# A change to a kernel

A Trainium2 kernel in raw Bass. Each change is traced through the code before it is run; then its result is given, and at the end why.

## The inputs

From the reference program:

~~~python
D_MODEL = 1024
BATCH = 1
SEQ = 256
DEPTH = 2
CHUNK = 64
N_MIXERS = 2
POOL_WINDOWS = (2, 4, 8, 16)
N_POOL_GROUPS = len(POOL_WINDOWS)
POOL_GROUP_DIM = D_MODEL // N_POOL_GROUPS
HEAD_DIM = 64
N_HEADS = D_MODEL // HEAD_DIM
Q_BLOCK = 128
D_FF_DENSE = ((8 * D_MODEL // 3 + 127) // 128) * 128
N_EXPERTS = 8
TOP_K = 2
D_FF_EXPERT = 7 * D_MODEL // 2
RMS_EPS = 1e-6
N_POOL_LAYERS = (DEPTH + 1) // 2
N_ATTN_LAYERS = DEPTH // 2
N_DENSE_LAYERS = (DEPTH + 1) // 2
N_MOE_LAYERS = DEPTH // 2
NEG_INF = -1e30
kernel_name = "hybrid_pool_fox_moe_trunk"
_drawn_inputs = setup_inputs
def setup_inputs(seed: int = 0) -> dict:
    key = jax.random.key(seed)
    ks = jax.random.split(key, 16)
    D, H = D_MODEL, N_HEADS
    def nrm(k, shape, fan_in):
        return jax.random.normal(k, shape, jnp.float32) * (fan_in ** -0.5)
    x = jax.random.normal(ks[0], (BATCH, SEQ, D), jnp.float32)
    norm_g = 1.0 + 0.05 * jax.random.normal(ks[1], (DEPTH, 4, D), jnp.float32)
    pool_w = nrm(ks[2], (N_POOL_LAYERS, N_POOL_GROUPS, POOL_GROUP_DIM, POOL_GROUP_DIM), POOL_GROUP_DIM)
    pool_scale = 1.0 + 0.1 * jax.random.normal(ks[3], (N_POOL_LAYERS, D), jnp.float32)
    attn_w_in = nrm(ks[4], (N_ATTN_LAYERS, D, 3 * D + H), D)
    attn_b_f = 3.0 + 0.5 * jax.random.normal(ks[5], (N_ATTN_LAYERS, H), jnp.float32)
    attn_w_out = nrm(ks[6], (N_ATTN_LAYERS, D, D), D)
    ffn_w_gate = nrm(ks[7], (N_DENSE_LAYERS, D, D_FF_DENSE), D)
    ffn_w_up = nrm(ks[8], (N_DENSE_LAYERS, D, D_FF_DENSE), D)
    ffn_w_down = nrm(ks[9], (N_DENSE_LAYERS, D_FF_DENSE, D), D_FF_DENSE)
    moe_w_router = nrm(ks[10], (N_MOE_LAYERS, D, N_EXPERTS), D)
    moe_w_gate = nrm(ks[11], (N_MOE_LAYERS, N_EXPERTS, D, D_FF_EXPERT), D)
    moe_w_up = nrm(ks[12], (N_MOE_LAYERS, N_EXPERTS, D, D_FF_EXPERT), D)
    moe_w_down = nrm(ks[13], (N_MOE_LAYERS, N_EXPERTS, D_FF_EXPERT, D), D_FF_EXPERT)
    return {"x": x, "norm_g": norm_g, "pool_w": pool_w, "pool_scale": pool_scale,
            "attn_w_in": attn_w_in, "attn_b_f": attn_b_f, "attn_w_out": attn_w_out,
            "ffn_w_gate": ffn_w_gate, "ffn_w_up": ffn_w_up, "ffn_w_down": ffn_w_down,
            "moe_w_router": moe_w_router, "moe_w_gate": moe_w_gate,
            "moe_w_up": moe_w_up, "moe_w_down": moe_w_down}
def setup_inputs(seed=0):
    import zlib
    import numpy as np
    out = dict(_drawn_inputs(seed))
    spreads = {}
    factors = {}
    for name, (base, spread) in spreads.items():
        noise = np.random.default_rng([zlib.crc32(name.encode()), seed]).standard_normal(out[name].shape)
        drawn = base * np.exp(spread * noise) if base else spread * noise
        out[name] = __import__('jax').numpy.asarray(drawn.astype(out[name].dtype))
    for name, factor in factors.items():
        out[name] = (out[name] * factor).astype(out[name].dtype)
    return out
~~~

## The kernel

This version passes the check below. Parts that the changes do not touch are left out, as marked.

~~~python
from contextlib import ExitStack
import numpy as np
import concourse.bass as bass
from concourse import mybir
P = 128
D = 1024
KB = D // P
T = 256
TB = T // P
HALF = 512
POOL_WINDOWS = (2, 4, 8, 16)
POOL_G = len(POOL_WINDOWS)
H = 16
HD = D // H
LO_ROW = 64
# ... lines 16 to 21 stand in the diff
EPS = 1e-6
NEG_INF = -1e30
UNIT = 2048
RAW_SLOTS = 10
EXTRA_SLOTS = 4
SPLIT_SLOTS = 3
FFN_U0 = 1
V_U0 = FFN_U0 + 3 * N_FG
QK_U0 = V_U0 + 4
OUT_U0 = QK_U0 + H // 2
MOE_U0 = OUT_U0 + 4
ROUND_UNITS = 6 * N_EG
# ... lines 34 to 38 left out
ELEMENTWISE = N_EG + N_BG
# ... lines 40 to 45 left out
C_IDENT = 0
C_ONES = 128
C_TRIS = 256
# ... lines 49 to 52 left out
WARM = (32, 30, 10, 8, 28, 8)
# ... lines 54 to 57 left out
    for tb in range(TB):
        for i, to in enumerate((sel, sel2)):
# ... lines 60 to 62 left out
    for tb in range(TB):
# ... lines 64 to 69 left out
    for tb in range(TB):
# ... lines 71 to 78 left out
def trunk(nc, x_d, norm_g, pool_w, pool_scale, w_in, b_f, w_out, ffn_gate, ffn_up, ffn_down,
# ... lines 80 to 87 left out
    with ExitStack() as ctx:
        def sb(name, shape, dt=f32):
            return ctx.enter_context(nc.sbuf_tensor(name, shape, dt))
        def sem(name):
            return ctx.enter_context(nc.semaphore(name))
        with nc.sbuf_tensor("raw_lo", [P, RAW_SLOTS, UNIT], f32r) as raw_lo:
            pass
        raw = sb("raw", [P, RAW_SLOTS, UNIT])
        w_hi = sb("w_hi", [P, SPLIT_SLOTS, UNIT], f32r)
        x = sb("x", [P, TB, D])
        xn = sb("xn", [P, TB, D])
        h_hi = sb("h_hi", [P, KB, T], f32r)
        h_lo = sb("h_lo", [P, KB, T], f32r)
        with nc.sbuf_tensor("o_hi", [P, KB, T], f32r) as o_hi:
            pass
        y = sb("y", [P, TB, D])
        with nc.sbuf_tensor("gain", [P, 2, D], f32) as gain:
# ... lines 105 to 112 left out
        silu = sb("silu", [P, HALF])
        act = sb("act", [P, HALF])
        with nc.sbuf_tensor("aT_b2", [P, HALF], f32) as aT_b2:
            pass
        aT_hi = sb("aT_hi", [P, HALF], f32r)
        aT_lo = sb("aT_lo", [P, HALF], f32r)
        with nc.sbuf_tensor("small_w", [P, KB, H + E], f32) as small_w:
# ... lines 120 to 123 left out
        wf2 = sb("wf2", [P, KB, 2 * H], f32r)
        wr2 = sb("wr2", [P, KB, 2 * E], f32r)
        bf = sb("bf", [H, 1])
        with nc.sbuf_tensor("bands", [P, POOL_G, 3 * P], f32) as bands, \
                nc.sbuf_tensor("scale", [P, D], f32) as scale:
            pass
# ... lines 130 to 135 stand in the diff
            fz = sa("fz", [H, T])
            fe = sa("fe", [H, T])
            fl = sa("fl", [H, T])
            ncT = sa("ncT", [H, T])
            ncT2 = sa("ncT2", [LO_ROW + H, T], f32r)
            mx = sa("mx", [P, H // 2, 4])
# ... lines 142 to 150 stand in the diff
        gselT = sb("gselT", [P, T])
        sel2 = sb("sel2", [P, TB, P])
# ... lines 153 to 161 left out
        over = sb("over", [P, TB, E])
# ... lines 163 to 168 left out
        order = sb("order", [P, 8])
# ... lines 170 to 173 left out
        with nc.sbuf_tensor("raw_extra_lo", [P, EXTRA_SLOTS, UNIT], f32r) as raw_extra_lo:
            pass
        raw_extra = sb("raw_extra", [P, EXTRA_SLOTS, UNIT])
        bank = [ctx.enter_context(nc.psum_tensor(f"bank{i}", [P, HALF], f32)) for i in range(8)]
        ident = consts[:, C_IDENT:C_IDENT + P]
# ... lines 179 to 184 stand in the diff
            return bank[(3, 5, 6, 7)[2 * tb + half]][:, :]
        raw_in = [sem(f"raw_in{i}") for i in range(RAW_SLOTS + EXTRA_SLOTS)]
        hi_ready = sem("hi_ready")
        lo_ready = sem("lo_ready")
        unit_used = sem("unit_used")
# ... lines 190 to 205 left out
        h_lo_done = sem("h_lo_done")
        y0_psum = sem("y0_psum")
        y_done = sem("y_done")
# ... lines 209 to 211 left out
        silu_done = sem("silu_done")
        act_done = sem("act_done")
        aT_psum = sem("aT_psum")
        aT_hi_done = sem("aT_hi_done")
        aT_lo_done = sem("aT_lo_done")
        small_hi = sem("small_hi")
        small_lo = sem("small_lo")
        f_psum = sem("f_psum")
# ... lines 220 to 227 left out
        mx_done = sem("mx_done")
# ... lines 229 to 234 left out
        o_lo_done = sem("o_lo_done")
# ... lines 236 to 251 left out
        ye_act = sem("ye_act")
        ye_dve = sem("ye_dve")
# ... lines 254 to 259 stand in the diff
        for u in range(MOE_U0):
            on_slot[u % RAW_SLOTS] += 32 if QK_U0 <= u < OUT_U0 else 16
            landed.append(on_slot[u % RAW_SLOTS])
        def moe_slot(j):
            place = EXPERT_RING[j % ROUND_UNITS]
            return (MOE_U0 + place) % RAW_SLOTS if place < RAW_SLOTS else place
        def moe_landed(p, j):
            s, places = moe_slot(j), [moe_slot(i) for i in range(ROUND_UNITS)]
            here = 16 * places.count(s)
            before = on_slot[s] if s < RAW_SLOTS else 0
# ... lines 270 to 273 left out
        def raw_slot(s):
            return raw[:, s, :] if s < RAW_SLOTS else raw_extra[:, s - RAW_SLOTS, :]
# ... lines 276 to 287 stand in the diff
            return (0, 8, 20, 32)[s]
# ... lines 289 to 310 left out
        def sq_at(n, tb):
            if n == 0:
                return tb + 1
# ... lines 314 to 321 stand in the diff
        def blocks_of(slot, n):
            return slot.rearrange("p (b n) -> p b n", n=n)
        def part(t, s, n):
            return blocks_of(t[:, s, :], n)
        def input_part(t, phase, b):
# ... lines 327 to 334 stand in the diff
            def rows(w, first, blocks, col, n):
                return w[first * P:(first + blocks) * P, col:col + n].rearrange("(b p) n -> p b n", p=P)
            def load(u, src, n):
                if u >= RAW_SLOTS:
                    sp.wait_ge(unit_used, u - RAW_SLOTS + 1)
                sp.dma_start(part(raw, u % RAW_SLOTS, n), src).then_inc(raw_in[u % RAW_SLOTS], 16)
# ... lines 341 to 345 left out
            sp.dma_start(scale[:, :], pool_scale.to_broadcast([P, D])).then_inc(scale_in, 16)
            sp.dma_start(gain[:, 1, :], norm_g[0, 1:2, :].to_broadcast([P, D])).then_inc(gain_first[1], 16)
# ... lines 348 to 350 left out
            sp.dma_start(small_w[:, :, 0:H],
                         w_in[0, :, 3 * D:3 * D + H].rearrange("(k p) n -> p k n", p=P)).then_inc(small_in, 16)
# ... lines 353 to 366 stand in the diff
                u = QK_U0 + j
                sp.wait_ge(unit_used, u - RAW_SLOTS + 1)
                for i in range(2):
                    sp.dma_start(part(raw, u % RAW_SLOTS, T)[:, :, i * P:(i + 1) * P],
                                 rows(w_in[0], 0, KB, i * D + j * P, P)).then_inc(raw_in[u % RAW_SLOTS], 16)
# ... lines 372 to 375 left out
            def raw_free(p, j):
                pair, at = divmod(j, 2 * ROUND_UNITS)
# ... lines 378 to 429 left out
            for tb in range(TB):
                for half in range(2):
                    cols = slice(half * HALF, (half + 1) * HALF)
                    sp.wait_ge(x_done, 2 * 3 + 2 * tb + half + 1)
                    sp.dma_start(out_d[0, tb * P:(tb + 1) * P, cols], x[:, tb, cols]).then_inc(out_in, 16)
# ... lines 435 to 448 stand in the diff
                nc.scalar.activation(xn[:, tb, :], x[:, tb, :], ACT.Square,
                                     accum_out=sums[:, n, tb, 0:1]).then_inc(sq_done, 1)
            def post_squares(n, tb, source, ready, squared, after=None):
                sc.wait_ge(*ready)
                for half in range(2):
                    if half == 1 and after is not None:
                        sc.wait_ge(yg_done, after)
                    nc.scalar.activation(squared(tb, half), source(tb, half), ACT.Square,
                                         accum_out=sums[:, n, tb, half:half + 1]).then_inc(sq_done, 1)
            def in_xn(tb, half):
# ... lines 459 to 480 left out
            input_hi(1, [1])
# ... lines 482 to 523 stand in the diff
            nc.scalar.activation(fl[:, :], fe[:, :], ACT.Ln, bias=1.0).then_inc(fl_done, 1)
# ... lines 525 to 531 stand in the diff
            def pT_copy(j):
                for i in range(2):
# ... lines 534 to 536 left out
                    nc.scalar.activation(pT[:, i, :], bank[4 + i][:, 0:3 * P], ACT.Copy).then_inc(pT_done, 1)
# ... lines 538 to 540 left out
            for j in range(H // 2):
# ... lines 542 to 549 left out
                for i in range(2):
                    for b in range(TB):
                        sc.wait_ge(mx_done, 2 * j + i + 1)
# ... lines 553 to 564 stand in the diff
            input_hi(3, [0])
# ... lines 566 to 573 left out
            def he_hi(p, ahead=0):
                for i in range(2):
                    sc.wait_ge(he_psum, p * 3 + (3 * ahead + i + 1))
                    nc.scalar.activation(h_hi[:, 4 * i:4 * i + 4, 0:P], bank_blocks(3, 6 + i),
                                         ACT.Copy).then_inc(he_hi_done, 1)
            he_hi(0)
            hi(MOE_U0 + 3)
            sc.wait_ge(pairs_done, 1)
# ... lines 582 to 588 stand in the diff
                    return p * ROUND_UNITS + (MOE_U0 + j + 1)
                q0 = p * ELEMENTWISE + N_FG
# ... lines 591 to 595 left out
                def silu_halves(s):
                    for h in range(halves_a(s)):
                        sc.wait_ge(unit_used, used(last_gate(s)))
                        sc.wait_ge(act_done, q0 + (2 * s - 1 + h if s else 0))
                        nc.scalar.activation(silu_a[h][:, :], bank[gate_bank[h]][:, :], ACT.Silu).then_inc(silu_done, 1)
                def aT_high_a(s, h):
                    if h == 1:
# ... lines 603 to 609 stand in the diff
                    hi_to(min(before_transpose(s) + 2, ROUND_UNITS - 1))
                    aT_high_a(s, 0)
                    if s == 1:
                        sc.wait_ge(gT_psum, p * 2 + 1)
                        nc.scalar.activation(gselT[:, :], bank[3][:, 0:T], ACT.Copy).then_inc(gT_done, 1)
# ... lines 615 to 649 left out
        def _(ve):
            steps = [0]
            def link(ins):
# ... lines 653 to 664 stand in the diff
                ve.wait_ge(sq_done, sq_at(n, first + blocks - 1))
# ... lines 666 to 695 left out
            def scale_bank(n, tb, to, source, ready, beside):
                gain_landed(n)
                if beside:
                    ve.wait_ge(*ready)
                else:
                    ve.wait_ge(sq_done, sq_at(n, tb))
                for half in (1, 0):
                    cols = slice(half * HALF, (half + 1) * HALF)
                    if beside and half == 0:
                        ve.wait_ge(sq_done, sq_at(n, tb) - 1)
                    nc.vector.tensor_tensor(to[:, tb, cols], source(tb, half), gain[:, n % 2, cols],
                                            ALU.mult).then_inc(yg_done, 1)
                yg[0] += 2
# ... lines 709 to 711 left out
            def input_lo(phase, blocks=range(TB)):
                for b in [2 * tb + i for tb in blocks for i in range(2)]:
                    ve.wait_ge(h_hi_done, 4 * phase + b + 1)
                    nc.vector.tensor_tensor(input_part(h_lo, phase, b), bank_blocks(phase, b),
                                            input_part(h_hi, phase, b).bitcast(f32),
                                            ALU.subtract).then_inc(h_lo_done, 1)
# ... lines 718 to 753 left out
            input_lo(1, [1])
            for i, (wide, at, n) in enumerate(((wf2, 0, H), (wr2, H, E))):
# ... lines 756 to 804 stand in the diff
            ve.wait_ge(fl_done, 1)
            link(nc.vector.tensor_tensor(fz[:, :], fz[:, :], fl[:, :], ALU.add))
            nc.vector.tensor_tensor_scan(ncT[:, :], fz[:, :], fz[:, :], 0.0, ALU.add, ALU.bypass).then_inc(dve, 1)
# ... lines 808 to 819 left out
            for j in range(H // 2):
# ... lines 821 to 839 left out
                for i in range(2):
                    ve.wait_ge(exp_done, 4 * j + 2 * i + 2)
                    link(nc.vector.reciprocal(rden[:, j, 2 * i:2 * i + 2], den[:, j, 2 * i:2 * i + 2]))
                    for b in range(TB):
# ... lines 844 to 854 stand in the diff
            nc.vector.tensor_scalar(tie, iota8, -1.0, float(E), ALU.mult, ALU.add)
            link(nc.vector.tensor_scalar(first, iota8, 0.0, float(2 * T * E), ALU.is_equal, ALU.mult))
# ... lines 857 to 958 left out
            ve.wait_ge(pairs_done, 1)
# ... lines 960 to 966 stand in the diff
                    for tb in range(TB):
                        for half in range(2):
                            cols = slice(half * HALF, (half + 1) * HALF)
                            ve.wait_ge(sc_psum, scattered + (2 * tb + half + 1))
                            nc.vector.tensor_tensor(y[:, tb, cols], y[:, tb, cols], bank[4 + 2 * tb + half][:, :],
                                                    ALU.add).then_inc(acc_done, 1)
                q0 = p * ELEMENTWISE + N_FG
# ... lines 974 to 1037 left out
        def _(pe):
            mm = nc.tensor.matmul
            def three(out, a_hi, a_lo, b_hi, b_lo, first, last):
                mm(out, a_hi, b_hi, start=first, stop=False)
                mm(out, a_hi, b_lo, start=False, stop=False)
                return mm(out, a_lo, b_hi, start=False, stop=last)
            def keep_warm(n, source=ident, to=bank[0]):
# ... lines 1045 to 1059 stand in the diff
                for k in range(KB):
                    step = three(to, wide[:, k, 0:n], wide[:, k, n:2 * n], h_hi[:, k, :], h_lo[:, k, :],
                                 k == 0, k == KB - 1)
                return step
# ... lines 1064 to 1093 left out
            def ffn_in(u, to, blocks=range(TB)):
                hi, lo = weights(u, FG)
                for tb in blocks:
                    tok = slice(tb * P, (tb + 1) * P)
                    for k in range(KB):
                        step = three(to[:, tb * FG:(tb + 1) * FG], h_hi[:, k, tok], h_lo[:, k, tok],
# ... lines 1100 to 1155 stand in the diff
                    pe.wait_ge(p_done, 2 * j + i + 1)
                    if j > 0:
                        pe.wait_ge(pT_done, 2 * (j - 1) + i + 1)
                    for c in range(3):
                        step = nc.tensor.transpose(bank[4 + i][:, c * P:(c + 1) * P], logit[:, i, c * P:(c + 1) * P],
                                                   ident)
                    step.then_inc(pT_psum, 1)
            def head_outputs(j):
                if j > 0:
                    pe.wait_ge(o_lo_done, j)
                for i in range(2):
                    pe.wait_ge(pT_done, 2 * j + i + 1)
                    c = (2 * j + i) * HD
                    to = bank[6][i * HD:(i + 1) * HD, :]
                    mm(to[:, 0:T], v[:, 0, c:c + HD], pT[:, i, 0:T], start=True, stop=False)
                    step = mm(to[:, P:T], v[:, 1, c:c + HD], pT[:, i, T:3 * P], start=False, stop=True)
                step.then_inc(o_psum, 1)
            for j in range(H // 2):
# ... lines 1174 to 1192 left out
                for b in range(TB):
# ... lines 1194 to 1197 left out
                    for i in range(2):
                        step = mm(logits(i, b), head_row[:, 2 * j + i, :], ncT2[:, 0:(b + 1) * P], start=False,
                                  stop=True)
                        if b == TB - 1:
# ... lines 1202 to 1224 stand in the diff
            input_transposed(3, 1)
            pe.wait_ge(h_lo_done, 4 * 4)
            three_t(bank[4][0:E, 0:T], wr2, E).then_inc(lgT_psum, 1)
# ... lines 1228 to 1233 left out
            ones, before = consts[:, C_ONES:C_ONES + P], consts[:, C_TRIS:C_TRIS + P]
# ... lines 1235 to 1357 left out
                def act_transposed(s):
                    pe.wait_ge(act_done, q0 + (N_EG + s + 1))
                    pe.wait_ge(aT_lo_done, q0 + (N_EG + s))
                    for m in range(units_b(s)):
                        step = nc.tensor.transpose(bank[2][:, m * P:(m + 1) * P], act[:, m * P:(m + 1) * P], ident)
                    step.then_inc(aT_psum, 1)
# ... lines 1364 to 1405 left out
        def _(po):
            free = {2: (xn_done, 2), 3: (x_done, 2), 4: (xn_done, 4), 5: (x_done, 4), 6: (xn_done, 6), 7: (x_done, 6)}
            for n in range(2, 8):
# ... lines 1409 to 1416 stand in the diff
                nc.gpsimd.memset(y[:, tb, :], 0.0).then_inc(acc_done, 1)
            iota_a = consts[:, C_IOTA:C_IOTA + P]
            po.wait_ge(gpos_done, 1)
# ... lines 1420 to 1455 left out
    tok = np.arange(T)
# ... lines 1457 to 1478 left out
~~~

## The check

Each version is built for the chip and then run in the instruction-level simulator with its race detector on. The run must end, and the outputs must be finite and agree with the reference within bounds. A version can fail by a data race, a semaphore race, a deadlock, NaN or inf, wrong values, a read of memory that it has not written, or a refusal by the build. The simulator fills memory that was never written with NaN and refuses most reads of bytes that still belong to an earlier tile.

## Change 1, to the kernel above

~~~diff
--- before.py
+++ after.py
@@ -16,6 +16,8 @@
 F_DENSE = 2816
 FG = 256
 N_FG = F_DENSE // FG
+N_FS = 1 + (F_DENSE - FG) // HALF
+LAST_FS = N_FS - 1
 E = 8
 F_EXP = 3584
 N_EG = F_EXP // HALF
@@ -130,6 +132,8 @@
         with ExitStack() as attn:
             def sa(name, shape, dt=f32):
                 return attn.enter_context(nc.sbuf_tensor(name, shape, dt))
+            with nc.sbuf_tensor("w_hi_q", [P, UNIT], f32r) as w_hi_q:
+                pass
             qk = sa("qk", [P, 2 * T])
             logit = sa("logit", [P, 2, 3 * P])
             pT = sa("pT", [P, 2, 3 * P])
@@ -142,9 +146,19 @@
             nmx = sa("nmx", [P, H // 2, 4])
             den = sa("den", [P, H // 2, 4])
             rden = sa("rden", [P, H // 2, 4])
+            with nc.sbuf_tensor("w_hi_h", [P, UNIT], f32r) as w_hi_h:
+                pass
             head_row = sa("head_row", [LO_ROW + H, H, P], f32r)
+            with nc.sbuf_tensor("silu_w", [P, HALF], f32) as silu_w, nc.sbuf_tensor("act_w", [P, HALF], f32) as act_w, \
+                    nc.sbuf_tensor("aT_hi_w", [P, HALF], f32r) as aT_hi_w, \
+                    nc.sbuf_tensor("aT_lo_w", [P, HALF], f32r) as aT_lo_w:
+                pass
             o_lo = sa("o_lo", [P, KB, T], f32r)
+            with nc.sbuf_tensor("w_hi_v", [P, UNIT], f32r) as w_hi_v:
+                pass
             v = sa("v", [P, TB, D])
+            aT_hi_x = sa("aT_hi_x", [P, HALF], f32r)
+            aT_lo_x = sa("aT_lo_x", [P, HALF], f32r)
         ye = sb("ye", [P, D])
         sel = sb("sel", [P, TB, P])
         gsel = sb("gsel", [P, TB, P])
@@ -179,6 +193,7 @@
         lgT = act[0:E, 0:T]
         silu_a = (silu, aT_b)
         act_a = (act, h_b.rearrange("p k c -> p (k c)"))
+        silu_d, act_d = (silu, silu_w), (act, act_w)
         gate_bank, up_bank = (0, 1), (7, 6)
         aT_bs = (aT_b, aT_b2)
         def last_out(tb, half):
@@ -254,6 +269,7 @@
         sc_psum = sem("sc_psum")
         acc_done = sem("acc_done")
         last_psum = sem("last_psum")
+        down_half = sem("down_half")
         sel_ready = sem("sel_ready")
         pool_step = sem("pool_step")
         landed, on_slot = [], [0] * RAW_SLOTS
@@ -276,12 +292,34 @@
         def lo_slot(s):
             return raw_lo[:, s, :] if s < RAW_SLOTS else raw_extra_lo[:, s - RAW_SLOTS, :]
         landed += [moe_landed(0, j) for j in range(SPLIT_SLOTS + 1)]
-        def u_gate(g):
-            return FFN_U0 + (0 if g == 0 else 3 * g - 1 + 0)
-        def u_up(g):
-            return u_gate(g) + 1
-        def u_down(g):
-            return FFN_U0 + (3 * g + 4 if g < N_FG - 1 else 3 * g + 2)
+        def units_f(s):
+            return 1 if s == 0 else 2
+        def u_gate(s):
+            return FFN_U0 + (0, 2)[s] if s < 2 else FFN_U0 + 6 * s - 5
+        def u_up(s):
+            return u_gate(s) + units_f(s)
+        def u_down(s):
+            return FFN_U0 + 6 * s + (6 if s == 0 else 5)
+        def f_block(s):
+            return 0 if s == 0 else 4 * s - 2
+        def at_f(s, tb):
+            return 1 if s == 0 else 2 * s + tb
+        def aT_dense(s, tb):
+            if s == LAST_FS:
+                return ((aT_hi_x, aT_lo_x), (aT_hi, aT_lo))[tb]
+            return ((aT_hi, aT_lo), (aT_hi_w, aT_lo_w))[tb]
+        def hi_place(u):
+            if u >= QK_U0:
+                return u % SPLIT_SLOTS
+            if u < 3:
+                return (3, 1, 2)[u]
+            return (1, 5, 3, 4, 2, 0)[(u + 2) % 6]
+        def hi_slot(u):
+            s = hi_place(u)
+            return w_hi[:, s, :] if s < SPLIT_SLOTS else (w_hi_h, w_hi_q, w_hi_v)[s - SPLIT_SLOTS][:, :]
+        def hi_free(u):
+            earlier = [i for i in range(u) if hi_place(i) == hi_place(u)]
+            return earlier[-1] + 1 if earlier else None
         def units_b(s):
             return 4 if s < N_BG - 1 else 2
         def j_gate(s):
@@ -314,8 +352,6 @@
             if n == 7:
                 return 20 + 2 * tb + 2
             before, pre = 2 + 6 * ((n - 1) // 2), n % 2 == 0
-            if n in (3, 4):
-                return before + (4 + tb + 1 if pre else 2 * tb + 2)
             return before + 3 * tb + (3 if pre else 2)
         def slot_of(u):
             return u % RAW_SLOTS if u < MOE_U0 else moe_slot(u - MOE_U0)
@@ -327,8 +363,10 @@
             if phase == 0:
                 return t[:, 2 * b:2 * b + 2, :]
             return t[:, 4 * (b % 2):4 * (b % 2) + 4, (b // 2) * P:(b // 2 + 1) * P]
+        def input_bank(phase, b):
+            return (3, 7, 1, 2)[b] if phase == 3 and b < 4 else b
         def bank_blocks(phase, b):
-            return bank[b][:, :].rearrange("p (b n) -> p b n", n=T if phase == 0 else P)
+            return bank[input_bank(phase, b)][:, :].rearrange("p (b n) -> p b n", n=T if phase == 0 else P)
         block = ctx.enter_context(nc.Block())
         @block.sync
         def _(sp):
@@ -353,14 +391,15 @@
             sp.dma_start(small_w[:, :, H:H + E],
                          w_router[0].rearrange("(k p) n -> p k n", p=P)).then_inc(small_in, 16)
             sp.dma_start(bf[:, :], b_f.rearrange("o h -> h o")).then_inc(small_in, 16)
-            for u in range(FFN_U0 + 2, V_U0):
-                for g in range(N_FG):
-                    if u == u_gate(g):
-                        load(u, rows(ffn_gate[0], 0, KB, g * FG, FG), FG)
-                    elif u == u_up(g):
-                        load(u, rows(ffn_up[0], 0, KB, g * FG, FG), FG)
-                    elif u == u_down(g):
-                        load(u, rows(ffn_down[0], 2 * g, 2, 0, D), D)
+            for s in range(1, N_FS):
+                for i in range(2):
+                    load(u_gate(s) + i, rows(ffn_gate[0], 4 * i, 4, FG + (s - 1) * HALF, HALF), HALF)
+                for i in range(2):
+                    load(u_up(s) + i, rows(ffn_up[0], 4 * i, 4, FG + (s - 1) * HALF, HALF), HALF)
+                for i in range(units_f(s - 1)):
+                    load(u_down(s - 1) + i, rows(ffn_down[0], f_block(s - 1) + 2 * i, 2, 0, D), D)
+            for i in range(2):
+                load(u_down(LAST_FS) + i, rows(ffn_down[0], f_block(LAST_FS) + 2 * i, 2, 0, D), D)
             for i in range(4):
                 load(V_U0 + i, rows(w_in[0], 4 * (i % 2), 4, 2 * D + (i // 2) * HALF, HALF), HALF)
             for j in range(H // 2):
@@ -435,14 +474,13 @@
             sp.wait_ge(out_in, 16 * 2 * TB)
         @block.scalar
         def _(sc):
-            def split_hi(slot, source, arrived, used):
+            def split_hi(to, source, arrived, used):
                 sc.wait_ge(raw_in[source], arrived)
                 if used is not None:
                     sc.wait_ge(unit_used, used)
-                nc.scalar.activation(w_hi[:, slot, :], raw_slot(source), ACT.Copy).then_inc(hi_ready, 1)
+                nc.scalar.activation(to, raw_slot(source), ACT.Copy).then_inc(hi_ready, 1)
             def hi(u):
-                split_hi(u % SPLIT_SLOTS, slot_of(u), landed[u],
-                         u - SPLIT_SLOTS + 1 if u >= SPLIT_SLOTS else None)
+                split_hi(hi_slot(u), slot_of(u), landed[u], hi_free(u))
             def squares(n, tb):
                 if n:
                     sc.wait_ge(x_done, n - 2 + tb + 1)
@@ -482,42 +520,53 @@
             sc.wait_ge(small_in, 48)
             nc.scalar.activation(wf2[:, :, 0:H], small_w[:, :, 0:H], ACT.Copy).then_inc(small_hi, 1)
             nc.scalar.activation(wr2[:, :, 0:E], small_w[:, :, H:H + E], ACT.Copy).then_inc(small_hi, 1)
-            def silu_group(q, used):
-                sc.wait_ge(unit_used, used)
-                if q is not None:
-                    sc.wait_ge(act_done, q)
-                nc.scalar.activation(silu[:, :], bank[0][:, :], ACT.Silu).then_inc(silu_done, 1)
-            def aT_high(hi_count, q):
+            def silu_dense(s, tb):
+                if tb == 0:
+                    sc.wait_ge(unit_used, u_gate(s) + units_f(s))
+                if s > 0:
+                    sc.wait_ge(act_done, at_f(s - 1, tb))
+                nc.scalar.activation(silu_d[tb][:, :], bank[tb][:, :], ACT.Silu).then_inc(silu_done, 1)
+            def aT_high(to, q):
                 sc.wait_ge(aT_psum, q)
-                nc.scalar.activation(aT_hi[:, :], bank[2][:, :],
-                                     ACT.Copy).then_inc(aT_hi_done, 1)
-            hi(3)
-            silu_group(None, u_gate(0) + 1)
-            for g in range(N_FG):
-                if g < N_FG - 1:
-                    hi(u_up(g + 1))
-                    hi(u_down(g))
-                    silu_group(g + 1, u_gate(g + 1) + 1)
-                    if g > 0:
-                        sc.wait_ge(unit_used, u_down(g - 1) + 1)
-                    aT_high(g + 1, g + 1)
-                    hi(u_down(g) + 1)
-                else:
-                    hi(V_U0)
-                    sc.wait_ge(unit_used, u_down(g - 1) + 1)
-                    aT_high(g + 1, g + 1)
-                    hi(V_U0 + 1)
+                nc.scalar.activation(to[:, :], bank[2][:, :], ACT.Copy).then_inc(aT_hi_done, 1)
+            def aT_high_dense(s, tb):
+                sc.wait_ge(aT_psum, at_f(s, tb))
+                if s == LAST_FS:
+                    sc.wait_ge(down_half, 1)
+                elif s > 0:
+                    sc.wait_ge(unit_used, u_down(s - 1) + units_f(s - 1))
+                nc.scalar.activation(aT_dense(s, tb)[0][:, :], bank[2 + tb][:, :], ACT.Copy).then_inc(aT_hi_done, 1)
+            split_dense = [3]
+            def hi_upto(u):
+                while split_dense[0] <= u:
+                    hi(split_dense[0])
+                    split_dense[0] += 1
+            hi_upto(u_gate(1))
+            silu_dense(0, 0)
+            for s in range(LAST_FS):
+                g = u_gate(s + 1)
+                hi_upto(g + 4)
+                aT_high_dense(s, 0)
+                hi_upto(g + 5)
+                if s > 0:
+                    aT_high_dense(s, 1)
+                for tb in range(TB):
+                    silu_dense(s + 1, tb)
+                hi_upto(g + 7)
+            hi_upto(V_U0 + 1)
+            for tb in range(TB):
+                aT_high_dense(LAST_FS, tb)
             def ffn_out(tb, half):
                 return bank[4 + 2 * tb + half][:, :]
             post_squares(3, 0, ffn_out, (y0_psum, 2), in_xn, after=3)
-            post_squares(3, 1, ffn_out, (unit_used, V_U0), in_xn)
+            hi_upto(V_U0 + 2)
             squares(4, 0)
+            hi_upto(V_U0 + 3)
             input_hi(2, [0])
+            post_squares(3, 1, ffn_out, (unit_used, V_U0), in_xn, after=5)
             squares(4, 1)
+            hi_upto(QK_U0)
             input_hi(2, [1])
-            hi(V_U0 + 2)
-            hi(V_U0 + 3)
-            hi(QK_U0)
             sc.wait_ge(fz_done, 1)
             nc.scalar.activation(fe[:, :], fe[:, :], ACT.Exp, scale=-1.0).then_inc(fe_done, 1)
             sc.wait_ge(fe_done, 1)
@@ -525,7 +574,7 @@
             for half in range(2):
                 sc.wait_ge(unit_used, V_U0 + 2 * half + 2)
                 for tb in range(TB):
-                    nc.scalar.activation(v[:, tb, half * HALF:(half + 1) * HALF], bank[4 + 2 * half + tb][:, :],
+                    nc.scalar.activation(v[:, tb, half * HALF:(half + 1) * HALF], bank[4 + 2 * tb + half][:, :],
                                          ACT.Copy).then_inc(v_done, 1)
                 if half == 0:
                     hi(QK_U0 + 1)
@@ -553,12 +602,12 @@
                         nc.scalar.activation(logit[:, i, b * P:(2 * b + 1) * P], logit[:, i, b * P:(2 * b + 1) * P],
                                              ACT.Exp, bias=nmx[:, j, 2 * i + b:2 * i + b + 1],
                                              accum_out=den[:, j, 2 * i + b:2 * i + b + 1]).then_inc(exp_done, 1)
+            hi(OUT_U0 + 2)
             pT_copy(H // 2 - 1)
             out_hi(H // 2 - 1)
-            for i in range(2):
-                hi(OUT_U0 + 2 + i)
+            hi(OUT_U0 + 3)
             def attn_out(tb, half):
-                return bank[(1, 2, 3, 7)[2 * tb + half]][:, :]
+                return bank[(3, 7, 1, 2)[2 * tb + half]][:, :]
             post_squares(5, 0, attn_out, (y0_psum, 3), in_xn, after=7)
             squares(6, 0)
             post_squares(5, 1, attn_out, (unit_used, MOE_U0), in_xn, after=9)
@@ -582,7 +631,7 @@
             pairs = sc.value_load(rtab_i[0:1, 0:1], min_val=PAIRS, max_val=PAIRS + X_PAIRS)
             with sc.Fori(0, pairs) as p:
                 def hi_e(j):
-                    split_hi((MOE_U0 + j) % SPLIT_SLOTS, moe_slot(j),
+                    split_hi(w_hi[:, (MOE_U0 + j) % SPLIT_SLOTS, :], moe_slot(j),
                              moe_landed(p, j if j < ROUND_UNITS else j + ROUND_UNITS),
                              p * ROUND_UNITS + (MOE_U0 + j - SPLIT_SLOTS + 1))
                 def used(j):
@@ -603,7 +652,7 @@
                         sc.wait_ge(unit_used, used(j_down(s, 0) + 1))
                     elif s > 0:
                         sc.wait_ge(unit_used, used(j_down(s - 1, 1) + 1))
-                    aT_high(p * N_EG + (N_FG + 2 * s + h + 1), q0 + (2 * s + h + 1))
+                    aT_high(aT_hi, q0 + (2 * s + h + 1))
                 hi_to(last_gate(0) + 2)
                 silu_halves(0)
                 for s in range(N_BG):
@@ -653,12 +702,12 @@
                 steps[0] += 1
                 ins.then_inc(dve, 1)
                 ve.wait_ge(dve, steps[0])
-            def split_lo(slot, source, ready):
+            def split_lo(high, source, ready):
                 ve.wait_ge(hi_ready, ready)
-                nc.vector.tensor_tensor(lo_slot(source), raw_slot(source), w_hi[:, slot, :].bitcast(f32),
+                nc.vector.tensor_tensor(lo_slot(source), raw_slot(source), high.bitcast(f32),
                                         ALU.subtract).then_inc(lo_ready, 1)
             def lo(u):
-                split_lo(u % SPLIT_SLOTS, slot_of(u), u + 1)
+                split_lo(hi_slot(u), slot_of(u), u + 1)
             def root(n, first, blocks=1):
                 m, m4, r, t, p = (root_t[:, i, first:first + blocks] for i in range(5))
                 total = sums[:, n, first:first + blocks, 0]
@@ -756,49 +805,66 @@
                 ve.wait_ge(small_hi, i + 1)
                 nc.vector.tensor_tensor(wide[:, :, n:2 * n], small_w[:, :, at:at + n], wide[:, :, 0:n].bitcast(f32),
                                         ALU.subtract).then_inc(small_lo, 1)
-            def gated(q, used):
-                ve.wait_ge(silu_done, q)
-                ve.wait_ge(unit_used, used)
-                ve.wait_ge(aT_psum, q - 1) if not isinstance(q, int) or q > 1 else None
-                nc.vector.tensor_tensor(act[:, :], silu[:, :], bank[1][:, :], ALU.mult).then_inc(act_done, 1)
+            def gated_dense(s, tb):
+                ve.wait_ge(silu_done, at_f(s, tb))
+                if tb == 0:
+                    ve.wait_ge(unit_used, u_up(s) + units_f(s))
+                if s > 0:
+                    ve.wait_ge(aT_psum, at_f(s - 1, tb))
+                nc.vector.tensor_tensor(act_d[tb][:, :], silu_d[tb][:, :], bank[1 if s == 0 else 2 + tb][:, :],
+                                        ALU.mult).then_inc(act_done, 1)
             def aT_low(q):
                 ve.wait_ge(aT_hi_done, q)
                 nc.vector.tensor_tensor(aT_lo[:, :], bank[2][:, :], aT_hi[:, :].bitcast(f32),
                                         ALU.subtract).then_inc(aT_lo_done, 1)
-            lo(3)
-            gated(1, u_up(0) + 1)
-            for g in range(N_FG):
-                if g < N_FG - 1:
-                    lo(u_up(g + 1))
-                    lo(u_down(g))
-                    aT_low(g + 1)
-                    lo(u_down(g) + 1)
-                    gated(g + 2, u_up(g + 1) + 1)
-                else:
-                    lo(V_U0)
-                    aT_low(g + 1)
-                    lo(V_U0 + 1)
+            def aT_low_dense(s, tb):
+                high, low = aT_dense(s, tb)
+                ve.wait_ge(aT_hi_done, at_f(s, tb))
+                nc.vector.tensor_tensor(low[:, :], bank[2 + tb][:, :], high[:, :].bitcast(f32),
+                                        ALU.subtract).then_inc(aT_lo_done, 1)
+            split_dense = [3]
+            def lo_upto(u):
+                while split_dense[0] <= u:
+                    lo(split_dense[0])
+                    split_dense[0] += 1
+            lo_upto(u_gate(1))
+            gated_dense(0, 0)
+            for s in range(LAST_FS):
+                g = u_gate(s + 1)
+                lo_upto(g + 4)
+                aT_low_dense(s, 0)
+                lo_upto(g + 5)
+                if s > 0:
+                    aT_low_dense(s, 1)
+                lo_upto(g + 7)
+                if s == LAST_FS - 1:
+                    lo_upto(V_U0)
+                for tb in range(TB):
+                    gated_dense(s + 1, tb)
+            lo_upto(V_U0 + 1)
+            for tb in range(TB):
+                aT_low_dense(LAST_FS, tb)
             def ffn_out(tb, half):
                 return bank[4 + 2 * tb + half][:, :]
             scale_bank(3, 0, y, ffn_out, (y0_psum, 2), True)
             root(3, 0)
             scaled_ready()
             add_normed(3, 0, y)
-            scale_bank(3, 1, y, ffn_out, None, False)
             root(4, 0)
             norm_x(4, 0)
+            input_lo(2, [0])
+            scale_bank(3, 1, y, ffn_out, (unit_used, V_U0), True)
             root(3, 1)
-            input_lo(2, [0])
             scaled_ready()
             add_normed(3, 1, y)
+            lo_upto(V_U0 + 2)
             root(4, 1)
             norm_x(4, 1)
             input_lo(2, [1])
-            lo(V_U0 + 2)
-            lo(V_U0 + 3)
+            lo_upto(V_U0 + 3)
             ve.wait_ge(small_in, 48)
             ve.wait_ge(f_psum, 1)
-            link(nc.vector.tensor_scalar(fz[:, :], bank[2][0:H, 0:T], bf[:, 0:1], None, ALU.add))
+            link(nc.vector.tensor_scalar(fz[:, :], bank[1][0:H, 0:T], bf[:, 0:1], None, ALU.add))
             nc.vector.scalar_tensor_tensor(fe[:, :], fz[:, :], -1.0, fz[:, :], ALU.mult, ALU.max).then_inc(fz_done, 1)
             link(nc.vector.tensor_scalar(fz[:, :], fz[:, :], -1.0, 0.0, ALU.mult, ALU.max))
             lo(QK_U0)
@@ -844,11 +910,11 @@
                         lt = logit[:, i, b * P:(2 * b + 1) * P]
                         step = nc.vector.tensor_scalar(lt, lt, rden[:, j, 2 * i + b:2 * i + b + 1], None, ALU.mult)
                     step.then_inc(p_done, 1)
+            lo(OUT_U0 + 2)
             out_lo(H // 2 - 1)
-            for i in range(2):
-                lo(OUT_U0 + 2 + i)
+            lo(OUT_U0 + 3)
             def attn_out(tb, half):
-                return bank[(1, 2, 3, 7)[2 * tb + half]][:, :]
+                return bank[(3, 7, 1, 2)[2 * tb + half]][:, :]
             iota = consts[:, C_IOTA:C_IOTA + P]
             iota8 = consts[:, C_IOTA:C_IOTA + E]
             tie, key, place, small, base, cap, big, incl, more, shift, first = (ctab[:, i, :] for i in range(11))
@@ -960,7 +1026,7 @@
             pairs = ve.value_load(rtab_i[0:1, 0:1], min_val=PAIRS, max_val=PAIRS + X_PAIRS)
             with ve.Fori(0, pairs) as p:
                 def lo_e(j):
-                    split_lo((MOE_U0 + j) % SPLIT_SLOTS, moe_slot(j), p * ROUND_UNITS + (MOE_U0 + j + 1))
+                    split_lo(w_hi[:, (MOE_U0 + j) % SPLIT_SLOTS, :], moe_slot(j), p * ROUND_UNITS + (MOE_U0 + j + 1))
                 def used(j):
                     return p * ROUND_UNITS + (MOE_U0 + j + 1)
                 def accumulate(scattered):
@@ -1045,15 +1111,14 @@
                 for _ in range(n):
                     mm(to[:, 0:P], source, source, start=True, stop=True)
             def weights(u, n):
-                s = u % SPLIT_SLOTS
                 pe.wait_ge(lo_ready, u + 1)
-                return part(w_hi, s, n), blocks_of(lo_slot(slot_of(u)), n)
+                return blocks_of(hi_slot(u), n), blocks_of(lo_slot(slot_of(u)), n)
             def input_transposed(phase, tb):
                 pe.wait_ge(xn_done, 2 * phase + tb + 1)
                 for i in range(2):
                     for k in range(4):
                         c = (4 * i + k) * P
-                        step = nc.tensor.transpose(bank[2 * tb + i][:, k * P:(k + 1) * P], xn[:, tb, c:c + P],
+                        step = nc.tensor.transpose(bank[input_bank(phase, 2 * tb + i)][:, k * P:(k + 1) * P], xn[:, tb, c:c + P],
                                                    ident)
                     step.then_inc(tr_done, 1)
             def three_t(to, wide, n):
@@ -1100,56 +1165,103 @@
                                      hi[:, k, :], lo[:, k, :], k == 0, k == KB - 1)
                 if TB - 1 in blocks:
                     step.then_inc(unit_used, 1)
-            def transpose_act(q, sources):
-                pe.wait_ge(act_done, q)
-                pe.wait_ge(aT_lo_done, q - 1) if not isinstance(q, int) or q > 1 else None
-                for i, source in enumerate(sources):
-                    step = nc.tensor.transpose(bank[2][:, i * P:(i + 1) * P], source, ident)
-                step.then_inc(aT_psum, 1)
             for tb in range(TB):
                 input_transposed(1, tb)
                 pe.wait_ge(h_lo_done, 4 + 2 * tb + 2)
                 ffn_in(u_gate(0), bank[0], [tb])
                 ffn_in(u_up(0), bank[1], [tb])
             pe.wait_ge(x_done, 2)
-            for g in range(N_FG):
-                if g < N_FG - 1:
-                    pe.wait_ge(silu_done, g + 1)
-                    ffn_in(u_gate(g + 1), bank[0])
-                transpose_act(g + 1, [act[:, tb * FG + f * P:tb * FG + (f + 1) * P] for f in range(2) for tb in range(TB)])
-                if g < N_FG - 1:
-                    ffn_in(u_up(g + 1), bank[1])
-                pe.wait_ge(aT_lo_done, g + 1)
-                hi, lo = weights(u_down(g), D)
+            def ffn_wide(u, i, banks, free):
+                hi, lo = weights(u + i, HALF)
                 for tb in range(TB):
+                    tok = slice(tb * P, (tb + 1) * P)
+                    if i == 0 and free[tb] is not None:
+                        pe.wait_ge(*free[tb])
+                    for k in range(4):
+                        kb = 4 * i + k
+                        step = three(banks[tb][:, :], h_hi[:, kb, tok], h_lo[:, kb, tok], hi[:, k, :], lo[:, k, :],
+                                     kb == 0, kb == KB - 1)
+                step.then_inc(unit_used, 1)
+            def act_transposed(s, tb):
+                pe.wait_ge(act_done, at_f(s, tb))
+                if s == 0:
+                    sources = [act[:, t * FG + f * P:t * FG + (f + 1) * P] for f in range(2) for t in range(TB)]
+                else:
+                    sources = [act_d[tb][:, f * P:(f + 1) * P] for f in range(4)]
+                for i, source in enumerate(sources):
+                    step = nc.tensor.transpose(bank[2 + tb][:, i * P:(i + 1) * P], source, ident)
+                step.then_inc(aT_psum, 1)
+            def ffn_down(s, i, blocks, between=None):
+                hi, lo = weights(u_down(s) + i, D)
+                for tb in blocks:
                     for half in range(2):
                         cols = slice(half * HALF, (half + 1) * HALF)
                         for f in range(2):
-                            tok = slice(f * T + tb * P, f * T + (tb + 1) * P)
-                            step = three(bank[4 + 2 * tb + half][:, :], aT_hi[:, tok], aT_lo[:, tok],
-                                         hi[:, f, cols], lo[:, f, cols], g == 0 and f == 0, g == N_FG - 1 and f == 1)
-                    if g == N_FG - 1 and tb == 0:
-                        step.then_inc(y0_psum, 1)
-                step.then_inc(unit_used, 1)
+                            high, low = aT_dense(s, 0 if s == 0 else tb)
+                            at = f * T + tb * P if s == 0 else (2 * i + f) * P
+                            step = three(bank[4 + 2 * tb + half][:, :], high[:, at:at + P], low[:, at:at + P],
+                                         hi[:, f, cols], lo[:, f, cols], s == 0 and f == 0,
+                                         s == LAST_FS and i == 1 and f == 1)
+                        if half == 0 and between is not None:
+                            between()
+                if TB - 1 in blocks:
+                    step.then_inc(unit_used, 1)
+                return step
+            for s in range(LAST_FS):
+                gate_free = [(silu_done, at_f(s, tb)) for tb in range(TB)] if s > 0 else [(silu_done, 1), (act_done, 1)]
+                up_free = [(aT_lo_done, at_f(s, tb)) for tb in range(TB)] if s > 0 else [(aT_lo_done, 1), None]
+                ffn_wide(u_gate(s + 1), 0, bank[0:2], gate_free)
+                act_transposed(s, 0)
+                ffn_wide(u_gate(s + 1), 1, bank[0:2], None)
+                if s > 0:
+                    act_transposed(s, 1)
+                for i in range(2):
+                    ffn_wide(u_up(s + 1), i, bank[2:4], up_free)
+                if s < LAST_FS - 1:
+                    pe.wait_ge(aT_lo_done, at_f(s, 1))
+                    for i in range(units_f(s)):
+                        ffn_down(s, i, range(TB))
+            s = LAST_FS - 1
+            pe.wait_ge(aT_lo_done, at_f(s, 1))
+            ffn_down(s, 0, [0])
+            act_transposed(LAST_FS, 0)
+            ffn_down(s, 1, [0]).then_inc(down_half, 1)
+            act_transposed(LAST_FS, 1)
+            pe.wait_ge(aT_lo_done, at_f(LAST_FS, 0))
+            ffn_down(LAST_FS, 0, [0])
+            ffn_down(LAST_FS, 1, [0]).then_inc(y0_psum, 1)
+            ffn_down(s, 0, [1])
+            ffn_down(s, 1, [1])
+            pe.wait_ge(aT_lo_done, at_f(LAST_FS, 1))
+            ffn_down(LAST_FS, 0, [1])
+            ffn_down(LAST_FS, 1, [1], lambda: input_transposed(2, 0))
             def v_unit(i, blocks=range(TB)):
                 hi, lo = weights(V_U0 + i, HALF)
                 for tb in blocks:
                     tok = slice(tb * P, (tb + 1) * P)
                     for k in range(4):
                         kb = 4 * (i % 2) + k
-                        step = three(bank[4 + 2 * (i // 2) + tb][:, :], h_hi[:, kb, tok], h_lo[:, kb, tok],
+                        step = three(bank[4 + 2 * tb + i // 2][:, :], h_hi[:, kb, tok], h_lo[:, kb, tok],
                                      hi[:, k, :], lo[:, k, :], kb == 0, kb == KB - 1)
                 if TB - 1 in blocks:
                     step.then_inc(unit_used, 1)
-            keep_warm(WARM[1])
-            for tb in range(TB):
-                input_transposed(2, tb)
+            def forget(tb):
+                tok = slice(tb * P, (tb + 1) * P)
+                for k in range(KB):
+                    step = three(bank[1][0:H, tok], wf2[:, k, 0:H], wf2[:, k, H:2 * H], h_hi[:, k, tok],
+                                 h_lo[:, k, tok], k == 0, k == KB - 1)
+                return step
+            pe.wait_ge(small_lo, 2)
+            for tb in range(TB):
+                if tb == 1:
+                    input_transposed(2, 1)
+                pe.wait_ge(h_lo_done, 2 * 4 + 2 * tb + 1)
+                v_unit(0, [tb])
                 pe.wait_ge(h_lo_done, 2 * 4 + 2 * tb + 2)
-                v_unit(0, [tb])
                 v_unit(1, [tb])
-            pe.wait_ge(small_lo, 2)
-            three_t(bank[2][0:H, 0:T], wf2, H).then_inc(f_psum, 1)
-            v_unit(2)
+                step = forget(tb)
+                v_unit(2, [tb])
+            step.then_inc(f_psum, 1)
             v_unit(3)
             def heads_transposed(j):
                 for i in range(2):
@@ -1202,23 +1314,32 @@
                             step.then_inc(s_psum, 1)
                 if j > 0:
                     head_outputs(j - 1)
-            heads_transposed(H // 2 - 1)
-            head_outputs(H // 2 - 1)
-            pe.wait_ge(o_lo_done, H // 2)
-            pe.wait_ge(mx_done, H)
-            for w, tb in ((0, 0), (0, 1), (1, 0), (2, 0), (3, 0), (1, 1), (2, 1), (3, 1)):
+            def out_part(w, tb):
                 hi, lo = weights(OUT_U0 + w, D)
                 tok = slice(tb * P, (tb + 1) * P)
                 for half in range(2):
                     cols = slice(half * HALF, (half + 1) * HALF)
                     for i in range(2):
                         k = 2 * w + i
-                        step = three(bank[(1, 2, 3, 7)[2 * tb + half]][:, :], o_hi[:, k, tok], o_lo[:, k, tok],
+                        step = three(bank[(3, 7, 1, 2)[2 * tb + half]][:, :], o_hi[:, k, tok], o_lo[:, k, tok],
                                      hi[:, i, cols], lo[:, i, cols], k == 0, k == KB - 1)
                 if w == 3 and tb == 0:
                     step.then_inc(y0_psum, 1)
                 if tb == 1:
                     step.then_inc(unit_used, 1)
+            pe.wait_ge(o_lo_done, 4)
+            out_part(0, 0)
+            out_part(1, 0)
+            pe.wait_ge(mx_done, H)
+            out_part(0, 1)
+            heads_transposed(H // 2 - 1)
+            head_outputs(H // 2 - 1)
+            out_part(2, 0)
+            out_part(1, 1)
+            pe.wait_ge(o_lo_done, H // 2)
+            out_part(3, 0)
+            out_part(2, 1)
+            out_part(3, 1)
             keep_warm(WARM[2])
             input_transposed(3, 0)
             keep_warm(WARM[4], to=bank[5])
@@ -1409,8 +1530,8 @@
                 po.wait_ge(*free[n])
                 po.dma_start(gain[:, n % 2, :],
                              norm_g[n // 4, n % 4:n % 4 + 1, :].to_broadcast([P, D])).then_inc(gain_in[n % 2], 16)
-                if n == 2:
-                    po.wait_ge(y_done, 4)
+                if n == 4:
+                    po.wait_ge(unit_used, V_U0 + 3)
                     po.dma_start(head_row[:, :, :], heads_d.bitcast(f32r)).then_inc(heads_in, 16)
             po.wait_ge(unit_used, MOE_U0)
             for tb in range(TB):
~~~

### Trace

1. The hunks in order.
- Constants: `N_FS = 1 + 2560 // 512 = 6`, `LAST_FS = 5`.
- SBUF: aliases `w_hi_q`, `w_hi_h`, `w_hi_v`, `silu_w`, `act_w`, `aT_hi_w`, `aT_lo_w` under the attention buffers, plus real `aT_hi_x`, `aT_lo_x`.
- New `silu_d`, `act_d` and semaphore `down_half`.
- New unit maps `u_gate`, `u_up`, `u_down`, and high-part places `hi_place`, `hi_slot`, `hi_free`.
- `sq_at` loses its case for n 3 and 4. `input_bank` sends phase 3 to banks 3, 7, 1, 2.
- Sync: the FFN loads are rewritten by step s, into `raw` and `raw_in`.
- Scalar: `split_hi` takes a target; `silu_dense`, `aT_high_dense`, `hi_upto`; new post-norm order; v banks swapped.
- Vector: `split_lo`, `gated_dense`, `aT_low_dense`, `lo_upto`; `fz` read from bank 1; new order for n 3 and 4.
- Tensor: `ffn_wide`, `act_transposed`, `ffn_down`, the split tail, `v_unit`, `forget`, `out_part`.
- Pool: `head_row` loads at n == 4 after `unit_used` 34 + 3.

2. Unit constants. `V_U0 = 1 + 3 * 11 = 34`, `QK_U0 = 38`, `OUT_U0 = 46`, `MOE_U0 = 50`. The dense part must fill units 1 to 33. Step 0 needs 1 + 1 + 1 units, and steps 1 to 5 need 6 each: 33 units. The total agrees.

3. The maps by hand.
- s = 0: gate 1, up 2, down `1 + 0 + 6` = 7.
- s = 1: gate 3, 4; up 5, 6; down `1 + 6 + 5` = 12, 13.
- s = 2: gate `1 + 12 - 5` = 8, 9; up 10, 11; down 18, 19.
- s = 3: gate 14, 15; up 16, 17; down 24, 25.
- s = 4: gate 20, 21; up 22, 23; down 30, 31.
- s = 5: gate 26, 27; up 28, 29; down `1 + 30 + 5` = 36, 37.

Does anything own 32 and 33? No gate or up unit follows step 5, so its down units should come directly after 31. The expression `FFN_U0 + 6 * s + (6 if s == 0 else 5)` has no case for the last step, while the removed one had `if g < N_FG - 1 else`. Units 32 and 33 belong to nobody, and 36 and 37 belong both to the last down weights and to V units 2 and 3.

4. The sync queue at this point. Its last dense lines are `load(u_down(LAST_FS) + i, ...)`, so `load(36, ffn_down rows)` waits for `unit_used` 27 and writes `raw[:, 6, :]`. `load(37, ...)` waits for 28 and writes slot 7. Then `load(V_U0 + i, ...)` runs: 34 waits for 25 (slot 4), 35 for 26 (slot 5), 36 for 27 (slot 6), 37 for 28 (slot 7). All four waits are already met once the first load of 37 has passed.

5. What orders the two writes of slot 6? The first DMA increments `raw_in[6]`, but sync never waits on `raw_in` between them. Count 28 of `unit_used` comes from `ffn_wide(u_gate(5), 1, ...)`, which reads units 26 and 27 and does not depend on that DMA. The Trainium skill, "DMA: Bandwidth & Descriptors", says two DMAs through the same engine and queue are not ordered in their writes, and only the full completion count orders them. So two full-unit writes of `raw[:, 6, :]` are unordered, and likewise for slot 7. This holds on every schedule.

6. Is that point reached? Step s = 3 of the tensor loop consumes gate and up 20 to 23... with s + 1 = 4, then down(3) 24, 25, leaving `unit_used` at 26. At s = 4, gate 26 gives 27 and gate 27 gives 28. Those units need `hi(26)` and `hi(27)`, which scalar issues in `hi_upto(g + 7)` with g = 20, and vector in its own `lo_upto(g + 7)`. Loads 26 and 27 wait for counts 17 and 18. All of these precede the missing unit 32, so sync does get to the doubled loads.

7. Later consequence of the hole. Scalar at s = 4 has g = 26 and ends with `hi_upto(33)`. `hi(32)` waits for `landed[32]` on `raw_in[2]`: units 2, 12, 22, 32 make 64. Only 48 arrive, since unit 32 is never loaded. The next load on slot 2 is 42, behind `unit_used` 33. Vector's `lo(32)` waits for `hi_ready` 33 before `gated_dense(5, 0)`, so `act_done` never reaches `at_f(5, 0)` = 10. Tensor stops in `act_transposed(LAST_FS, 0)`. `unit_used` stays at 30, because units 30 and 31 are released only with block 1. A deadlock follows in every run that goes on.

8. Remaining places: high-part slots. `hi_place` for 3 to 8 uses (u + 2) % 6: 5, 0, 1, 2, 3, 4, giving 0, 1, 5, 3, 4, 2. Unit 3 takes place 0; the earlier places 3, 1, 2 belonged to units 0, 1, 2. `hi_free(4)` is 2, since unit 1 held place 1. `hi_free(6)` is 1. Every overwrite thus waits for the latest earlier user, so this closes with `return earlier[-1] + 1`.

9. Dense activation counters. `at_f(s, tb)`: 1, then 2, 3, up to 10, 11, total 11 = `N_FG`. The expert loop's `q0 = p * ELEMENTWISE + N_FG` keeps its base. `aT_high` in that loop now waits only on `q0 + (2 * s + h + 1)`, unchanged in value.

10. Banks in the dense loop. Step 0 puts `aT` in bank 2 and up(1) is accumulated in banks 2 and 3. `up_free` at s = 0 is `(aT_lo_done, 1)` and None; bank 3's earlier phase-1 reads are closed by `pe.wait_ge(h_lo_done, 4 + 2 * tb + 2)`. For s > 0, banks 2 and 3 wait for `aT_lo_done` at the same tb. Transposes into them wait for `act_done`, behind vector's read of up. No conflict appears.

11. `ffn_wide` writes banks 0 and 1 after `silu_done`; bank 1 at s = 0 waits for `act_done` 1, which covers the up(0) read. Operands keep [P,512] outputs of one bank. `down_half` guards `aT_hi` and `aT_lo` reuse for the last tb = 1, whose earlier block-0 readers end with `ffn_down(s, 1, [0])`; step 4's block-1 operands sit in `aT_hi_w`, so they survive.

12. `forget` starts bank 1 columns 0 to 127, then later starts columns 128 to 255 after the first group has finished. Clearing bits of a finished group loses no data.

13. `head_row` aliases: Pool waits for `unit_used` 37, past all dense high parts. The exact SBUF overlay of the small aliases involves sizes above them, but each alias is no larger than the region printed after it, except that left-out lines hold a few neighbours.

14. Weighing. One wrong index gives two faults. The unordered pair of DMA writes into `raw` slots 6 and 7 is issued when `unit_used` reaches 28. The hang on unit 32 shows only after the remaining gate and up work has drained, at count 30. Both are certain in the code, and the double write is met first. The forecast is therefore a data race on the raw slots, with the deadlock as the close alternative should the detector take one queue's DMAs as ordered.

Verdict before the run: it fails with a data race (chance of passing: 2 in 100).

### Result

The version failed with a data race.

~~~text
RaceCondition: Single-core race (core 0)
WRITE(raw) without proper synchronization with prior op WRITE(raw) that updates raw_in6 to 64, but this WRITE only waited on raw_in6 >= 48. Both are SDMA packets (numbered per (queue, engine) ring, over the whole run, in the order their producers registered them): prior is packets on HWDGE queue of SP (qSPDynamicHW) engines 0,1,2,3,4,5,6,7,8,9,10,11,12,13,14,15 (#42 on engine 0); current is packets on HWDGE queue of SP (qSPDynamicHW) engines 0,1,2,3,4,5,6,7,8,9,10,11,12,13,14,15 (#46 on engine 0): same ring (engine 0), but no packet from #42 up to (not including) #46 carries DMB or WB, and a b [cut]
Prior Instruction I-117 :  SP DMACopy wait:S[unit_used]>=27 out=[dt.float32@raw_set+12288:[[20480, 128], [1024, 2], [1, 1024]]] in=[dt.float32@in_ffn_w_down_set+2359296:[[1024, 128], [131072, 2], [1, 1024]]] queue=qSPDynamicHW mode=Copy oob_is_err=True cce_op=AluOpType.bypass single_packet=False ant_dge_precooked=True  update:S[raw_in6]+=16
Current Instruction I-125 :  SP DMACopy wait:S[unit_used]>=27 out=[dt.float32@raw_set+12288:[[20480, 128], [512, 4], [1, 512]]] in=[dt.float32@in_attn_w_in_set+2560:[[3088, 128], [395264, 4], [1, 512]]] queue=qSPDynamicHW mode=Copy oob_is_err=True cce_op=AluOpType.bypass single_packet=False ant_dge_precooked=True  update:S[raw_in6]+=16
~~~

## Trying a fix

Steps 3 to 5 found this: I-117 is the load of unit 36 that `u_down(LAST_FS)` names, with source offset 2359296 = 18 * 128 * 1024, so `f_block(5)`. I-125 is V unit 2, with column offset 2560. Both wait for `unit_used` 27. A repair must return 32 for the last step.

~~~diff
--- before.py
+++ after.py
@@ -300,4 +300,6 @@
             return u_gate(s) + units_f(s)
         def u_down(s):
+            if s == LAST_FS:
+                return FFN_U0 + 6 * s + 1
             return FFN_U0 + 6 * s + (6 if s == 0 else 5)
         def f_block(s):
~~~

The last down weights become units 32 and 33, so slots 2 and 3 are filled and slots 6 and 7 get V units 36 and 37 alone. This removes the hang of step 7 as well. Units 30 to 35 take high places 3, 4, 2, 0, 1, 5, all distinct, and the counts 10, 11, 13, 14 of `sq_done` agree with the new order. The risk left is a fault in the new tail or attention order, partly resting on left-out lines. Chance of passing: 90 in 100.

The patched version passed the check.

The pass confirms that moving the last down weights to units 32 and 33 removes the race, and that the program runs to its end with both loaded. The patched version was not run on a chip. The patch cures the fault. It adds no wait and gives up no part of the change.

## Why change 1 failed

The deciding rule is that two DMAs on one queue are not ordered in their writes; a wait for the first DMA's full completion count, direct or implied by another wait, orders them. The Trainium skill, "DMA: Bandwidth & Descriptors", states it. Before the change each dense and V unit number had one load, and that load's wait for `unit_used` implied that the slot's previous load had landed and been consumed. A chip would be harmed: the slot's content is undefined, and the code then waits for `raw_in[2]` to reach 64, which it never does.

The trace in hindsight. Step 3 decided it, and steps 4 and 5 hold in their conclusion. Step 5 is wrong in one detail: `ffn_wide(u_gate(5), 1, ...)` reads only unit 27, and unit 26 is read by the call before it, which gives count 27. Neither call depends on the first DMA into slot 6.

Step 13 is false in "left-out lines hold a few neighbours": everything from `w_hi_q` to `aT_lo_x` is printed. In bytes per partition, `qk` 2048, `logit` 3072 and `pT` 3072 make 8192, exactly `w_hi_q`. `head_row`, `o_lo` and `v` are 8192 each, matching the aliases over them. No verdict rested on it.

The result settles the doubt in step 14 whether the detector takes one queue's DMAs as ordered: for these two writes it does not. The hang of step 7 recounts correctly (48 of 64; `unit_used` 30). The failing run stopped at the race and did not show it, and it is absent from the patched version.

To carry over. When a change renumbers streamed units by a closed formula, list every unit of the first, middle and last step and check that each number is loaded and belongs to exactly one unit. The last step often lacks the successors that the formula leaves room for.
